# A change to a kernel

A Trainium2 kernel in Tile. Each change is traced through the code before it is run; then its result is given, and at the end why.

## The inputs

From the reference program:

~~~python
D_MODEL = 1024
BATCH = 1
SEQ = 1024
DEPTH = 1
GRID_W = 64
HEAD_DIM = 64
N_HEADS_DIL = 8
N_HEADS_NA = 8
WIDTH_DIL = N_HEADS_DIL * HEAD_DIM
WIDTH_NA = N_HEADS_NA * HEAD_DIM
DIL_PATTERNS = ((128, 1), (512, 4), (2048, 16))
QUERY_BLOCK = 64
NA_ROWS_MAX = 8
NA_COLS = 16
T5_BUCKETS = 32
T5_MAX_DISTANCE = 1024
D_FF = 2816
CONV_WIDTH = 3
RMS_EPS = 1e-6
IN_SPLITS = (WIDTH_DIL, WIDTH_DIL, WIDTH_DIL, WIDTH_NA, WIDTH_NA, WIDTH_NA, D_MODEL, D_MODEL)
IN_COLS = sum(IN_SPLITS)
kernel_name = "hybrid_dilated_neighbourhood_gated_encoder"
_drawn_inputs = setup_inputs
def setup_inputs(seed: int = 0) -> dict:
    key = jax.random.key(seed)
    ks = jax.random.split(key, 20)
    f32 = jnp.float32
    nrm = lambda k, shape, s: (jax.random.normal(k, shape, f32) * s)
    return {
        "x": nrm(ks[0], (BATCH, SEQ, D_MODEL), 1.0),
        "c": nrm(ks[1], (BATCH, D_MODEL), 1.0),
        "w_ada": nrm(ks[2], (DEPTH, D_MODEL, 6 * D_MODEL), D_MODEL ** -0.5),
        "b_ada": nrm(ks[3], (DEPTH, 6 * D_MODEL), 0.02),
        "g_mix": 1.0 + nrm(ks[4], (DEPTH, D_MODEL), 0.02),
        "w_in": nrm(ks[5], (DEPTH, D_MODEL, IN_COLS), D_MODEL ** -0.5),
        "rel_bias": nrm(ks[6], (T5_BUCKETS, N_HEADS_DIL), 0.5),
        "na_rpb": nrm(ks[7], (DEPTH, N_HEADS_NA, 2 * NA_ROWS_MAX - 1, 2 * NA_COLS - 1), 0.5),
        "w_branch_dil": nrm(ks[8], (DEPTH, WIDTH_DIL, D_MODEL), WIDTH_DIL ** -0.5),
        "w_branch_na": nrm(ks[9], (DEPTH, WIDTH_NA, D_MODEL), WIDTH_NA ** -0.5),
        "w_out": nrm(ks[10], (DEPTH, D_MODEL, D_MODEL), D_MODEL ** -0.5),
        "g_ffn": 1.0 + nrm(ks[11], (DEPTH, D_MODEL), 0.02),
        "w_up": nrm(ks[12], (DEPTH, D_MODEL, 2 * D_FF), D_MODEL ** -0.5),
        "conv_w": nrm(ks[13], (DEPTH, CONV_WIDTH, 2 * D_FF), CONV_WIDTH ** -0.5),
        "conv_b": nrm(ks[14], (DEPTH, 2 * D_FF), 0.01),
        "w_down": nrm(ks[15], (DEPTH, D_FF, D_MODEL), D_FF ** -0.5),
        "g_final": 1.0 + nrm(ks[16], (D_MODEL,), 0.02),
    }
def setup_inputs(seed=0):
    import zlib
    import numpy as np
    out = dict(_drawn_inputs(seed))
    spreads = {}
    factors = {'g_mix': 8.0, 'g_ffn': 4.053, 'conv_b': 21.502, 'g_final': 8.289}
    for name, (base, spread) in spreads.items():
        noise = np.random.default_rng([zlib.crc32(name.encode()), seed]).standard_normal(out[name].shape)
        drawn = base * np.exp(spread * noise) if base else spread * noise
        out[name] = __import__('jax').numpy.asarray(drawn.astype(out[name].dtype))
    for name, factor in factors.items():
        out[name] = (out[name] * factor).astype(out[name].dtype)
    return out
~~~

## The kernel

This version passes the check below. Parts that the changes do not touch are left out, as marked.

~~~python
import collections
import contextlib
import math
import itertools
import numpy as np
import concourse.bass as bass
from concourse import mybir
FT = mybir.dt.float32
FR = mybir.dt.float32r
AF = mybir.ActivationFunctionType
OP = mybir.AluOpType
PSUM = bass.MemoryType.PSUM
# ... lines 13 to 23 left out
def hybrid_encoder(tc, xT, c, w_ada, small, w_in, p1_bias, p23_bias, na_bias, ln2_mult, ident, w_br, w_out,
# ... lines 25 to 308 left out
    with tc.manual_schedule(engines={e.engine for e in (sp, act, dve, pool, pe)}):
# ... lines 310 to 865 left out
    with tc.manual_schedule(engines={e.engine for e in (pe, act, dve)}):
# ... lines 867 to 916 left out
    with tc.tile_pool(name="gate", bufs=1, reuse_waits="tile") as work:
        sp_order.enter_context(tc.manual_schedule(engines={sp.engine}))
# ... lines 919 to 927 left out
        sp_order.enter_context(tc.manual_schedule(engines={e.engine for e in (sp, act, dve, pool, pe)}))
# ... lines 929 to 1133 left out
    last_conv, first_st = [], {}
# ... lines 1135 to 1219 left out
    late_mm.enter_context(tc.manual_schedule(engines={pe.engine}))
# ... lines 1221 to 1233 left out
    with tc.tile_pool(name="up", bufs=2, reuse_waits="tile") as work:
# ... lines 1235 to 1247 left out
        def up_products(t, st, seq=range(7)):
            u, ys = [{}, {}], {}
            def done(i, hf, src):
                u[i][hf] = src
                if t == FF - 1:
                    if len(u[0]) + len(u[1]) == 4:
                        last_conv.append(lambda: [finish(i, 1) for i in range(2)])
# ... lines 1255 to 1295 left out
        with tc.manual_schedule(engines={act.engine, dve.engine, pool.engine}):
# ... lines 1297 to 1320 left out
            t2_split(3)
            t1_sum(0)
            scale(5)
            t1_sum(1)
            t1_split(0)
            scale(6)
            t1_split(1)
            t1_sum(2)
            t1_sum(3)
            t1_split(2)
            t1_split(3)
            for k in range(4):
                t_split("T3", k, m2[k], dshift[:, k:k + 1])
            for k in range(4):
                late["B22"].append((half_tile(FR), half_tile(FR)))
                shifted(m2[4 + k], shift2[:, 4 + k:5 + k], *late["B22"][k])
            for k in range(4):
                dve.tensor_tensor(m1[4 + k], m1[4 + k], t2[k], OP.subtract)
                late["T4"].append((half_tile(FR), half_tile(FR)))
                operand(m1[4 + k], *late["T4"][k], pool)
        for g in gens[:2]:
            advance(g)
        late_mm.close()
        for t in range(FF):
            nxt = iter(())
            if t + 2 < FF:
                raw[t + 2] = up_load(t + 2)
            if 0 < t < FF - 1:
                nxt = a_operands(raw.pop(t + 1), 4, s_home, sts[t + 1], last=t + 2 == FF,
                                 w_at=None if t == 1 else 0, spot=extra if t == 1 else None)
                next(nxt)
            elif t == 0:
                nxt = prep[1]
            for j in gens[t] if t < 3 else up_products(t, sts[t]):
                if j in (((2, 5), (2, 3, 5))[t] if t < 2 else (1, 2, 5)):
                    next(nxt, None)
                if t == FF - 2 and j == 1:
                    more = b_operands(0, movs[0])
                    next(more)
                if t == FF - 2 and j == 4:
                    next(more)
                if t == FF - 2 and j == 6:
                    order = contextlib.ExitStack()
                    order.enter_context(tc.manual_schedule(engines={act.engine, dve.engine}))
                    next(more)
                if t == FF - 1 and j == 0:
                    first = a_operands(down_load(*jobs[0]), G, lambda t: (work1[t], 3), first_st)
                    oppool2.release()
                    work2 = tc.alloc_tile_pool(name="down2", bufs=1, side="right", reuse_waits="tile")
                    reserve(work2, [("B11", 4096, G)] + [(n + e, 2048, G) for n in ("T3", "T1", "T2") for e in "hl"])
                if t == FF - 1 and j in (1, 2, 3):
                    next(more)
                if t == FF - 1 and j == 2:
                    next(first)
    up1.release()
    for p in oppools[::-1]:
        p.release()
    x3 = {}
    def x3_load(q):
        for m, hf in ((q + 4, 1), (q, 0), (q, 1), (q + 4, 0)):
            x3[m, hf] = load_x(x_scr, hf, m)
    work1 = {n: tc.alloc_tile_pool(name=n, bufs=1, reuse_waits="tile") for n in ("wsh", "wsl", "B21", "B22", "T4")}
    for n in ("wsh", "wsl"):
        reserve(work1[n], ((n, 3072, 3),))
    for n in ("B21", "B22", "T4"):
        reserve(work1[n], [(n + e, 2048, G) for e in "hl"])
    ends = {}
    sts = [first_st] + [{} for _ in jobs[1:]]
    for _ in range(3):
        next(first)
        next(more)
    order.close()
    sp_order = contextlib.ExitStack()
    sp_order.enter_context(tc.manual_schedule(engines={sp.engine}))
    x3_load(0)
    for n, (g0, q) in enumerate(jobs):
        nxt = iter(())
        if n + 1 < len(jobs):
            nxt = a_operands(down_load(*jobs[n + 1]), G, lambda t: (work1[t], 3), sts[n + 1])
        if n < 3:
# ... lines 1401 to 1409 stand in the diff
                          in_psum=True):
            if j in (0, 1, 2, 5):
                next(nxt, None)
            if q == 2 and j in (0, 3, 5) or q == 3 and j > 0:
                next(more)
    def end_weights(m):
        raw = wpool.tile([128, KT, 128], FT, name="wraw")
        sp.dma_start(raw[:, :4].rearrange("p (a b) m -> p a b m", a=2),
                     w_down[m].rearrange("p (a b) m -> p a b m", a=2)[:, :, 9:11])
        w = big([128, 2, 4, 128], FR)
        split(raw[:, :4], w[:, 0], w[:, 1], dve)
        return w[:, 0], w[:, 1]
    def end_norm(hf, cs, bc, m):
        xx = x3[m, hf][:, cs]
        dve.scalar_tensor_tensor(xx, xx, g_fin[:, m:m + 1], bc, OP.mult, OP.mult)
        sp.dma_start(out[m][:, halves[hf]][:, cs], xx)
    end_w = {m: end_weights(m) for m in range(2)}
    before = None
    with tc.manual_schedule(engines={dve.engine}):
        for hf, cs in ((0, slice(0, 512)), (1, slice(0, 256)), (1, slice(256, 512))):
            n = cs.stop - cs.start
            late = []
            for m in range(KT):
                if hf == 0 and m + 2 < KT:
                    end_w[m + 2] = end_weights(m + 2)
                p = ps.tile([128, 512], FT, name="pj", bufs=6)[:, :n]
                product(p, end_w[m], lambda i: [t[:, cs] for t in ends[hf, i]], n=4)
                xx = x3[m, hf][:, cs]
                dve.scalar_tensor_tensor(xx, p, ada[:, 40 + m:41 + m], xx, OP.mult, OP.add)
                if before and m >= 1:
                    end_norm(*before, m - 1)
                sq = wide()[:, :n]
                act.activation(sq, xx, AF.Square)
                if m == 0:
                    sqa = sq
                elif m < 6:
                    pool.tensor_tensor(sqa, sqa, sq, OP.add)
                else:
                    late.append(sq)
            if before:
                for m in range(KT - 1, KT):
                    end_norm(*before, m)
            pcol = ps.tile([128, 512], FT, name="pcol")
            late.insert(0, sqa)
            for i, sq in enumerate(late):
                add_sums(pcol, sq, i == 0, i == len(late) - 1, n // 128)
            before = hf, cs, bcast(rstd_of(pcol, n // 128), ps, "pbc", n // 128)[:, :n]
        hf, cs, bc = before
        y = {m: wide().rearrange("p (t s) -> p t s", t=2) for m in range(0, KT, 2)}
        for m in range(KT):
            yy, xx = y[m // 2 * 2][:, m % 2], x3[m, hf][:, cs]
            if m < 8:
                dve.scalar_tensor_tensor(yy, xx, g_fin[:, m:m + 1], bc, OP.mult, OP.mult)
            else:
                act.activation(xx, xx, AF.Copy, scale=g_fin[:, m:m + 1])
                pool.tensor_tensor(yy, xx, bc, OP.mult)
        for m in (0,2,4,6):
            (act if m == 2 else sp).dma_start(out[m:m + 2, :, halves[hf]][:, :, cs].rearrange("t p s -> p t s"), y[m])
    for p in (work2, spare, mxpool, *list(work1.values())[::-1], keep, ps, dram, wpool, const):
        p.release()
_POS = np.array([4 * t + r for r in range(4) for t in range(256)])
def _bucket(rel):
    n, exact = 16, 8
    a = np.abs(rel)
    af = np.maximum(a, 1).astype(np.float32)
    large = exact + (np.log(af / np.float32(exact)) / np.float32(math.log(1024 / exact))
                     * np.float32(n - exact)).astype(np.int32)
    large = np.minimum(large, n - 1)
    return np.where(rel > 0, n, 0) + np.where(a < exact, a, large)
def _p1_index():
    p = np.arange(128)[:, None]
    def window(u0, u1):
        r, u = np.divmod(np.arange(4 * (u1 - u0)), u1 - u0)
        rel = 4 * (u0 + u - 16 - p % 32) + r - p // 32
        return np.where(np.abs(rel) <= 64, _bucket(rel), 32)
    none = np.full((128, 64), 32)
    return np.concatenate([none, window(32, 48), window(0, 32), window(32, 64), window(16, 32), none], axis=1)
def _p23_index():
    p, u = np.arange(128)[:, None], np.arange(384)[None, :]
    dt = u - 128 - p
    near, far = np.abs(dt) <= 64, dt % 4 == 0
    return np.where(near | far, _bucket(4 * dt), 32), np.where(near & far, math.log(2.0), 0.0).astype(np.float32)
def _na_index():
    parts = []
    p = np.arange(128)[:, None]
    for cb in range(4):
# ... lines 1496 to 1553 left out
~~~

## The check

Each version is built for the chip and then run in the instruction-level simulator with its race detector on. The run must end, and the outputs must be finite and agree with the reference within bounds. A version can fail by a data race, a semaphore race, a deadlock, NaN or inf, wrong values, a read of memory that it has not written, or a refusal by the build. The simulator fills memory that was never written with NaN and refuses most reads of bytes that still belong to an earlier tile. Tile gives a tile its slot at its first write; tiles of one tag take their slots in the order in which the code first writes them, while other ready work may be reordered; a deadlock over slots is found when the kernel is built. The race detector takes semaphore waits and drains, with what follows from them, as order. Queue order serves between TensorE's matmuls and transposes, except in the row-tile case below; on another engine it does not order a compute instruction's write after an earlier compute instruction's read, whatever the distance. It also counts as data races, when nothing orders them, two engines on one PSUM bank and 32-partition quadrant, reads included; two matmuls from different row tiles of one tiling mode into one bank and quadrant; and two Pool instructions in which different Q7 cores both read or both write the same 16 partitions, the cores being counted from each operand's start partition. A wait on an engine's compute instruction covers its earlier compute instructions. Most reads of SBUF or PSUM bytes last written under another tensor's name are refused, padding included.

## Change 1, to the kernel above

~~~diff
--- before.py
+++ after.py
@@ -1401,9 +1401,6 @@
             x3_load(n + 1)
         if n == 2:
             sp_order.close()
-        if n == 0:
-            with tc.manual_schedule(engines={act.engine, dve.engine}):
-                last_conv[0]()
         if q == 2:
             more = b_operands(g0 + G, movs[g0 + G]) if g0 + G < 9 else end_operands(ends)
         for j in products(sts[n], G, lambda b, k: movs[g0][b][k], lambda i, hf, src: acc(q + 4 * i, hf, src),
~~~

### Trace

1. The diff has one hunk, in the `for n, (g0, q) in enumerate(jobs)` loop. It deletes the `if n == 0:` block: the `with tc.manual_schedule(engines={act.engine, dve.engine}):` and the call `last_conv[0]()` inside it. Nothing is added: no tag, pool, shape or index changes. What goes is the instructions that `last_conv[0]` would trace on their engines, and the manual order around them.

2. What is `last_conv[0]`? The list begins empty at `last_conv, first_st = [], {}`. In `up_products`, `done(i, hf, src)` stores `u[i][hf] = src`, and for `t == FF - 1` it runs `if len(u[0]) + len(u[1]) == 4: last_conv.append(lambda: [finish(i, 1) for i in range(2)])`. The append stores a closure only; it traces nothing until it is called.

3. Run by hand. With `D_FF = 2816` there are 22 blocks of 128, one per trip; `end_weights` splits `w_down` by `a=2` and takes `9:11` of 11. So `FF` is 22. For t = 0, t = 5 and t = 9 the `t == FF - 1` test is false, and these trips do not append. For t = 21 the count goes 1, 2, 3, 4 over i in 0..1 and hf in 0..1, and the fourth result appends one closure. That closure covers `finish(0, 1)` and `finish(1, 1)`: both halves of the up and gate columns of the last trip, thus block 21 of the hidden dimension.

4. Is the closure called anywhere else? The loop `for t in range(FF)` has no call, nor do the `x3_load`, `products`, `end_weights` or output parts. The body of `finish` and lines 1255 to 1295 are left out, but they precede the deleted block, and the before version calls the closure exactly here. A second caller is not printed. With the call gone, nothing printed runs `finish(0, 1)` or `finish(1, 1)`.

5. Who reads what `finish` would have made? For a job with `q == 2`, `more = b_operands(g0 + G, movs[g0 + G]) if g0 + G < 9 else end_operands(ends)`. Group starts stay below 9, and blocks 9 and 10 of each half are left for the end, which agrees with `9:11` in `end_weights`. `end_operands(ends)` must fill `ends[hf, i]`, since `product(p, end_w[m], lambda i: [t[:, cs] for t in ends[hf, i]], n=4)` reads it. The four weights in a are blocks 9, 10, 20, 21, so one of the four moving operands carries the t = 21 results.

6. Do the reads cover half 1? The final loop takes `(0, slice(0, 512))`, then `(1, slice(0, 256))` and `(1, slice(256, 512))`, so both quarters of `hf` 1 go through the product. The operands for `hf` 0 and `hf` 1 of block 21 therefore derive from bytes that only `finish(0, 1)` and `finish(1, 1)` were to write. The body of `end_operands` is left out; whether its source is an SBUF tile or a DRAM scratch is not shown. Either way no printed writer remains.

7. Does the removal create a hang instead? The PSUM tiles saved in `u` lose their consumer, yet Tile's release follows a tile's recorded accessors, and the matmuls that wrote them remain. Removing readers takes waits away. No remaining wait is printed that needs an increment from the deleted instructions. This suspicion does not close into a cycle.

8. Does a race appear? The removed instructions on ScalarE and VectorE took with them their waits, but the later accesses each get their own dependencies from Tile. In this kernel, fewer readers of a PSUM bank add no collision. Space does not grow.

9. Could the output merely be wrong in value? That would need defined bytes at the unwritten place. A fresh buffer has none in this simulator, and a reused slot holds an earlier tile's bytes, most reads of which are refused. A DRAM scratch that was never written holds NaN.

10. Weighing: the missing producer in steps 4 to 6 is met on every schedule. The forecast is a read of memory never written, G; the nearest alternative is the NaN showing first, E, or a build refusal of an unwritten tile, H.

Verdict before the run: it reads memory that it has not written, or goes out of bounds (chance of passing: 3 in 100).

### Result

The version produced NaN or inf.

~~~text
NonfiniteError: as_7994 has 131072 nan elements, 100%
~~~

## Why change 1 failed

Another version passed the same check. Against the failing version:

~~~diff
--- before.py
+++ after.py
@@ -1407,6 +1407,9 @@
                           in_psum=True):
             if j in (0, 1, 2, 5):
                 next(nxt, None)
+            if n == 0 and j == 4:
+                with tc.manual_schedule(engines={act.engine, dve.engine}):
+                    last_conv[0]()
             if q == 2 and j in (0, 3, 5) or q == 3 and j > 0:
                 next(more)
     def end_weights(m):
~~~

The removed `last_conv[0]()` is the only printed call of the closure `lambda: [finish(i, 1) for i in range(2)]`, which `done` appends once when `t == FF - 1` and four products have arrived. Appending traces no instruction. So the two `finish` calls never become part of the program, and what they should produce is never written. The last trip's results are then consumed later, likely through `end_operands(ends)`, whose tiles feed `product(p, end_w[m], ...)`. The simulator fills unwritten memory with NaN, and the check found `as_7994` with 131072 NaN elements, 100%. That count equals 128 × 1024, as for 128 partitions and `SEQ` columns. The message does not say which source line owns `as_7994`; `finish` and `end_operands` are left out, so this link is likely, not shown.

The rule comes from the check's description of the simulator and from the code: a deferred closure must be called before its result is read. The repair's `if n == 0 and j == 4:` block calls it again, inside the `products` loop of the first job. That restores the computation, so it cures the fault. In the earlier kernel the removed `if n == 0:` block protected the same reads.

A chip would be harmed too, not run: it would compute from whatever bytes lay there, in place of what the two `finish` calls should have written.

The trace in hindsight. The cause was reached, but the forecast named the wrong kind of failure: step 10's "a read of memory never written" is not what the check reported; the message reports NaN, which step 9 had foreseen only for a DRAM scratch never written and step 10 ranked second. Step 4 decided the case: no other printed line calls the closure.

Steps 3, 5 and 6 rest on guesses, as `finish` and `end_operands` are left out: that the closure's `finish` calls cover both halves, and block 21. The count 131072, 100% NaN, does not by itself support a half. The numbers 22 blocks, `FF` 22 and four results before the one append agree with the printed lines. The result settles that no hidden line replaced the call; step 7's absence of a hang before this point holds.

To carry over. When a change deletes a call of a stored closure, look for another call before the readers of its results; if there is none, those results are never written, and the failure can surface as NaN rather than as a refused read.
